# A change to a kernel

A Trainium2 kernel in raw Bass. Each change is traced through the code before it is run; then its result is given, and at the end why.

## The inputs

From the reference program:

~~~python
D_MODEL = 1024
BATCH = 1
SEQ = 256
DEPTH = 2
D_MIX = D_MODEL
D_FF = 2816
NSA_HEADS = 8
NSA_KV_GROUPS = 2
NSA_HEAD_DIM = 64
NSA_GROUP_SIZE = NSA_HEADS // NSA_KV_GROUPS
NSA_OUT = NSA_HEADS * NSA_HEAD_DIM
NSA_KV_DIM = NSA_KV_GROUPS * NSA_HEAD_DIM
CMP_BLOCK = 32
CMP_STRIDE = 16
SLC_BLOCK = 64
SLC_TOPK = 8
WINDOW = 512
Q_BLOCK = 128
POOL_WINDOWS = (2, 4, 8, 16)
POOL_GROUPS = 4
POOL_GROUP_DIM = 64
POOL_DIM = POOL_GROUPS * POOL_GROUP_DIM
GLA_HEADS = 4
GLA_KEY_DIM = 32
GLA_VAL_DIM = 64
GLA_GATE_RANK = 16
GLA_TAU = 16.0
GLA_CHUNK = 64
GLA_QK = GLA_HEADS * GLA_KEY_DIM
GLA_OUT = GLA_HEADS * GLA_VAL_DIM
IN_SPLITS = (NSA_OUT, NSA_KV_DIM, NSA_KV_DIM, NSA_KV_DIM, NSA_KV_DIM, NSA_KV_DIM, NSA_KV_DIM,
             3 * NSA_HEADS, POOL_DIM, GLA_QK, GLA_QK, GLA_OUT, GLA_GATE_RANK, GLA_OUT)
D_IN = NSA_OUT + 6 * NSA_KV_DIM + 3 * NSA_HEADS + POOL_DIM + 2 * GLA_QK + 2 * GLA_OUT + GLA_GATE_RANK
ALPHA = (2.0 * DEPTH) ** 0.25
LN_EPS = 1e-5
def setup_inputs(seed=0):
    out = dict(first_inputs(seed))
    for name, value in second_inputs(seed + 1).items():
        if name != "x":
            out[name + "_2"] = value
    return out
def setup_inputs(seed=0):
    import zlib
    import numpy as np
    out = dict(_drawn_inputs(seed))
    spreads = {}
    factors = {'cmp_pe': 3.684,
     'gla_ba': 3.363,
     'gla_norm_g': 3.501,
     'ada_b_2': 2.834,
     'ln_mix_b_2': 3.331,
     'ln_ffn_g_2': 8.388,
     'ln_ffn_b_2': 9.415,
     'mlstm_conv_b_2': 4.379,
     'mlstm_norm_w_2': 35.122,
     'mlstm_skip_2': 42.294,
     's5_lambda_re_2': 64.0,
     's5_lambda_im_2': 54.36,
     's5_b_re_2': 47.824,
     's5_b_im_2': 63.448,
     's5_c_re_2': 63.232,
     's5_c_im_2': 49.792,
     's5_log_dt_2': 40.752,
     's5_b_glu_2': 23.86,
     'ln_mix_g_2': 3.007}
    for name, (base, spread) in spreads.items():
        noise = np.random.default_rng([zlib.crc32(name.encode()), seed]).standard_normal(out[name].shape)
        drawn = base * np.exp(spread * noise) if base else spread * noise
        out[name] = __import__('jax').numpy.asarray(drawn.astype(out[name].dtype))
    for name, factor in factors.items():
        out[name] = (out[name] * factor).astype(out[name].dtype)
    return out
~~~

## The kernel

This version passes the check below. Parts that the changes do not touch are left out, as marked.

~~~python
from contextlib import ExitStack
import numpy as np
import concourse.bass as bass
from concourse import mybir
F32 = mybir.dt.float32
F32R = mybir.dt.float32r
U32 = mybir.dt.uint32
ALU = mybir.AluOpType
ACT = mybir.ActivationFunctionType
AX_X = mybir.AxisListType.X
P = 128
SEQ = 256
NT = SEQ // P
D = 1024
KD = D // P
DEPTH = 2
D_FF = 2816
CHUNK = 512
# ... lines 19 to 26 left out
HEADS, HD, GROUPS = 8, 64, 2
REP = HEADS // GROUPS
# ... lines 29 to 31 left out
GLA_H, GLA_K, GLA_V, GLA_CHUNK, GLA_TAU = 4, 32, 64, 64, 16.0
# ... lines 33 to 46 left out
SLOTS = 4
SLOT = KD * CHUNK
# ... lines 49 to 81 left out
    at, cols, start = {}, [], 0
    for name, a in parts.items():
        a = np.asarray(a, np.float32)
        at[name] = (start, a.shape[1])
# ... lines 86 to 90 left out
        self.sem, self.value = sem, 0
# ... lines 92 to 96 left out
class Events:
    def __init__(self, sem, names):
        self.sem, self.names = sem, list(names)
        self.at = {n: i + 1 for i, n in enumerate(self.names)}
        assert len(self.at) == len(self.names)
        self.made = 0
    def inc(self, name, rep=0):
        assert self.at[name] + rep * len(self.names) == self.made + 1, (name, self.names[self.made % len(self.names)])
        self.made += 1
        return self.sem, 1
    def after(self, name, rep=0):
        return self.sem, rep * len(self.names) + self.at[name]
class Panel:
    def __init__(self, slot, landed, over, before):
        self.slot, self.landed, self.over, self.before = slot, landed, over, before
class Ring:
    def __init__(self, freed):
        self.freed, self.uses, self.landed = freed, [0] * (SLOTS + 1), [[0, 0] for _ in range(SLOTS + 1)]
        self.over, self.next = [[None, None] for _ in range(SLOTS + 1)], 0
    def take(self, slot=None, dmas=1, over=None):
        if slot is None:
            slot = self.next
            self.next = (slot + 1) % SLOTS
        self.landed[slot][0] += 16 * dmas
        if over is None:
            self.uses[slot] += 1
            over = self.freed[slot], self.uses[slot]
        before, self.over[slot] = self.over[slot], [over, over]
        return Panel(slot, self.landed[slot][0], over, [b for i, b in enumerate(before) if b is not None and b not in before[:i]])
    def take_place(self, place, over):
        slot, at = divmod(place, 2)
        self.landed[slot][at] += 16
        before, self.over[slot][at] = self.over[slot][at], over
# ... lines 130 to 132 left out
        self.place, self.landed, self.before = place, landed, before
TAIL = SLOTS
# ... lines 135 to 142 left out
HALF = SLOT // 2
UPPERS = 3
STAGES = ["ffn0", "ln0", "mix0", "ln1", "ffn1", "ln2", "ffn2", "ln3", "mix1", "ln4", "ffn3", "ln5",
          "mlstm", "ln6", "ffn4", "ln7", "s5", "ln8", "moe", "ln9"]
def build_program(nc, A, out, const_at, upto=None):
    stages = STAGES if upto is None else STAGES[:STAGES.index(upto) + 1]
    with ExitStack() as ctx:
        program(nc, A, out, const_at, stages, ctx)
def program(nc, A, out, const_at, stages, ctx):
    def sb(name, shape, dt=F32):
        return ctx.enter_context(nc.sbuf_tensor(name, shape, dt))
    def sem(name):
        return ctx.enter_context(nc.semaphore(name))
    psum = ctx.enter_context(nc.psum_tensor("psum", [P, 8, 512], F32))
# ... lines 157 to 170 left out
    cols_b = sb("cols_b", [P, 110])
# ... lines 172 to 181 left out
    ada_gb = sb("ada_gb", [8, CHUNK])
    over = sb("over", [1, 1], mybir.dt.int32)
# ... lines 184 to 189 left out
    places = (("ring", [P, SLOTS, SLOT]), ("tail", [P, HALF]), ("xT", [P, KD, SEQ]), ("z", [P, NT, D]), ("arena", [P, ARENA]))
    with ExitStack() as named:
        ring, tail, xT, z, arena = (named.enter_context(nc.sbuf_tensor(n, shape, F32)) for n, shape in places)
    ring_r, tail_r, xT_r, z_r, arena_r = (sb(n + "_r", shape, F32R) for n, shape in places)
    class Carve:
        def __init__(self, start=0, end=ARENA, of=None):
            self.at, self.end, self.of = start, end, arena if of is None else of
        def take(self, *dims, parts=P):
            n = int(np.prod(dims))
            v = self.of[0:parts, self.at:self.at + n]
            self.at += n
            assert self.at <= self.end, (self.at, self.end)
            if len(dims) == 1:
                return v
            names = "abcd"[:len(dims)]
            return v.rearrange(f"p ({' '.join(names)}) -> p {' '.join(names)}", **dict(zip(names[1:], dims[1:])))
    cv = Carve()
# ... lines 207 to 223 left out
    acc_done = sem("acc_done")
# ... lines 225 to 247 left out
    mixP = Events(sem("mix_pe"), ["ga", "gqk", "pre", "gv", "gr", "q0", "q1", "kdT", "at", "kskw", "dS", "vs", "vwgl", "kcvc",
                                  "gla0", "gla1", "s0", "s1", "cmp1", "t0", "t1", "v0", "s2", "v1", "s3", "cmp2", "sc",
                                  "t2", "u", "s4", "v2", "pool1", "t3", "pool2", "v3", "s5", "pcT", "oC", "t4", "oc0",
                                  "v4", "t5", "oc1", "wo0"])
    mixA = Events(sem("mix_act"), ["ga", "abs", "ex", "ln1", "eb", "enb", "ekd", "sr", "q0", "q1", "kdT", "kskw", "vs", "vw",
                                   "gates", "sq0", "sq1", "ss_std", "e0", "e1", "pT0", "pT1", "g1", "e2", "e3", "pT2",
                                   "pc_exp", "u", "pool1", "pT3", "e4", "pool2", "pcT", "oC", "oT0", "pT4", "e5", "pT5",
                                   "oT1"])
# ... lines 256 to 261 stand in the diff
    mlP = Events(sem("ml_pe"), [f"in{j}" for j in range(9)] + ["reps"] + [f"in{j}" for j in range(9, 16)] +
                 ["gates", "v0", "v1", "gsel"] + [f"v{j}" for j in range(2, 8)] + ["F"] + [f"q{j}" for j in six] +
                 ["abc", "q6", "q7", "S0", "S1", "T0", "T1"] + [f"n{j}" for j in eight] + [f"h{i}" for i in turned] +
                 ["wo0", "wo1", "wo2"])
    mlA = Events(sem("ml_act"), ["up0", "up1", "xh0", "xh1"] + [n for j in eight for n in (f"up{j + 2}", f"in{j}")] +
# ... lines 267 to 269 left out
    mlV = Events(sem("ml_dve"), ["lo0", "xl0", "xl1", "lo1", "bd_v", "spread"] +
# ... lines 271 to 275 left out
    mlG = Events(sem("ml_pool"), ["zeros"] + [f"y{i}" for i in turned])
# ... lines 277 to 305 left out
    def s5_dve_order():
# ... lines 307 to 315 left out
        return names + ["xl0", f"y{KD - 2}", "low0", f"y{KD - 1}", "xl1", "low1", "bias_low"] + [f"low{i}" for i in range(2, 8)]
    s5P = Events(sem("s5_pe"), [f"bt{i}" for i in range(4)] + s5_pe_order() +
                 ["gate00", "gate01", "val00", "val01", "gate10", "val10", "gate11", "val11"])
    s5A = Events(sem("s5_act"), ["dt", "mag", "abs", "cos", "mag2"] + [f"bt{i}" for i in range(4)] + s5_act_order() +
                 ["ones", "bias", "up0", "up1", "up2", "gelu1", "xh1", "up3", "sig00", "sig01"] +
                 [f"up{i}" for i in range(4, 8)] + ["sig10", "sig11"])
    s5V = Events(sem("s5_dve"), ["lam_dt", "turn", "b_wide", "b_next"] + s5_dve_order())
    s5G = Events(sem("s5_pool"), ["ct_clear"] + [n for k in range(KD) for n in (f"x{2 * k}", f"x{2 * k + 1}", f"c{k}")])
    rg = Ring(ring_freed)
    PN = {}
    def plan_ffn(key):
        base = FFN_HALVES * (5 if key == "moe" else key)
        for i in range(FFN_HALVES):
            PN[key, i] = rg.take_place(PLACE_OF[i], (halves_used, base + i + 1))
        PN[key, "upper"] = [rg.take(slot, dmas=0, over=(halves_used, base + FFN_HALVES)) for slot in (3, TAIL)]
        rg.next = 2
    STRIDE = {}
    for st in stages:
        if st.startswith("ffn"):
# ... lines 335 to 340 stand in the diff
                PN["mix", l, "in", i] = rg.take(i % 3, dmas=HEADS if i == Q_PANEL else 1, over=mixP.after(PANEL_END[i], l))
            PN["mix", l, "out", 0] = rg.take(1, dmas=GROUPS + 1, over=mixP.after("wo0", l))
            PN["mix", l, "out", 1] = rg.take(2, dmas=GROUPS + 1, over=(acc_done, 1 + l))
        elif st == "mlstm":
            for i in range(8):
                PN["ml", "in", i] = rg.take(i % 3, over=mlP.after(f"in{2 * i + 1}"))
            PN["ml", "upper"] = [rg.take(slot, dmas=0, over=mlP.after("in15")) for slot in (3, TAIL)]
            rg.next = 0
            for name, slot, last_use in (("bd", 0, "q7"), ("s", 2, "h00")):
                PN["ml", "scratch_" + name] = rg.take(slot, dmas=0, over=mlP.after(last_use))
            for i, slot in enumerate((3, 0, 1, 2)):
                PN["ml", "out", i] = rg.take(slot, over=mlP.after(f"wo{i}") if i < 3 else (acc_done, 3))
        elif st == "s5":
            for name in "sx":
                PN["s5", "scratch_" + name] = rg.take(dmas=0, over=s5P.after("y7") if name == "x" else s5G.after(f"x{S5_UNITS - 1}"))
            for i in range(4):
                PN["s5", "glu", i] = rg.take(i, over=s5P.after(("gate01", "val01", "gate11", "val11")[i]))
        elif st == "moe":
            MOE_BEFORE = [list(o) for o in rg.over]
            before = [list(n) for n in rg.landed]
            plan_ffn("moe")
            STRIDE["landed"] = [[b - a for a, b in zip(was, now)] for was, now in zip(before, rg.landed)]
            for i in range(PLACES):
                sem_, n = rg.over[i // 2][i % 2]
                PN["moe", i].before = sem_, n - FFN_HALVES
    def slot_of(pn):
        return tail if pn.slot == TAIL else ring[:, pn.slot, :]
    def landed(pn):
        return ring_landed[pn.slot], pn.landed
    def landed_half(pn, e=None):
        slot, at = divmod(pn.place, 2)
        n = pn.landed if e is None else e * STRIDE["landed"][slot][at] + pn.landed
        return (ring_landed, half_landed)[at][slot], n
    def place(pn, of=None):
        slot, at = divmod(pn.place, 2)
        return (ring if of is None else of)[:, slot, at * HALF:(at + 1) * HALF]
    def panel(pn, k, w, first=0):
        return slot_of(pn)[:, first:first + k * w].rearrange("p (k w) -> p k w", w=w)
    def load_panel(sp, pn, pieces):
        for freed, n in pn.before:
            sp.wait_ge(freed, n)
        for dst, src in pieces:
            sp.dma_start(dst, src).then_inc(ring_landed[pn.slot], 16)
    def load_half(sp, pn, src, e=None):
        if pn.before is not None:
            freed, n = pn.before
            sp.wait_ge(freed, n if e is None else e * FFN_HALVES + n)
# ... lines 388 to 418 left out
    def mix_params_sp(sp):
        def load(dst, src):
            load_param(sp, mix_params_landed, NMIX, dst, src)
        ada_b = A["ada_b_2"].rearrange("l (v r n) -> l v r n", v=6, n=CHUNK)
# ... lines 423 to 442 left out
    def columns_act(act):
        act.wait_ge(param_cols, 4)
        act.copy(cols_a[:, :], psum[:, 0, 0:120]).then_inc(param_ready, 1)
        act.copy(cols_b[:, :], psum[:, 1, 0:110]).then_inc(param_ready, 1)
        act.copy(lam[:, :], psum[:, 2, 0:96]).then_inc(param_ready, 1)
        act.copy(pe_col[:, :, :], psum[:, 3, 0:4 * CMP_BLOCK].rearrange("p (v j) -> p v j", v=4)).then_inc(param_ready, 1)
        act.wait_ge(param_ready, 4)
        act.activation(cond[:, :], cols_b[:, 96:104], ACT.Silu).then_inc(param_ready, 1)
# ... lines 451 to 486 left out
    def copy_xT_act(act, q, t):
        for b in range(2):
# ... lines 489 to 492 left out
            act.copy(dst, psum[:, i, :].rearrange("p (k n) -> p k n", k=4)).then_inc(xT_ready, 1)
# ... lines 494 to 511 left out
    def split_xT_dve(dve, q, t):
        for b in range(2):
# ... lines 514 to 516 left out
            dve.tensor_tensor(xT_r[:, part[0], part[1]], psum[:, i, :].rearrange("p (k n) -> p k n", k=4),
                              xh[:, t, part[0], :], ALU.subtract).then_inc(xl_ready, 1)
    def split_u_act(act, n, t):
        act.wait_ge(xT_ready, 4 * (7 if n == 0 else 9) + 2 * (t + 1))
        act.copy(xh[:, t, :, :], xT[:, :, t * P:(t + 1) * P]).then_inc(xh_ready, 1)
    def split_u_dve(dve, n, t):
        part = slice(t * P, (t + 1) * P)
        dve.wait_ge(xh_ready, NT * n + t + 1)
        dve.tensor_tensor(xT_r[:, :, part], xT[:, :, part], xh[:, t, :, :], ALU.subtract).then_inc(xl_ready, 2)
# ... lines 526 to 605 left out
    cv = Carve(of=arena_r)
    hT = cv.take(FT, SEQ)
    hTl = cv.take(FT, SEQ)
    cv = Carve(cv.at)
# ... lines 610 to 614 left out
    cv = Carve(ada_w_end - 2 * HALF)
# ... lines 616 to 622 left out
    xh = z_r[:, :, :].rearrange("p t (k n) -> p t k n", k=KD)
    upper = [ring_r[:, 3, 0:HALF], ring_r[:, 3, HALF:], tail_r[:, :]]
    cv = Carve(of=arena_r)
# ... lines 626 to 629 left out
    cv = Carve(cv.at)
    pick = cv.take(NT, P)
    spread = cv.take(NT, P)
    cv = Carve(cv.at, of=arena_r)
# ... lines 634 to 637 left out
    class Pass:
# ... lines 639 to 658 left out
        def before(self, g, lag=2):
# ... lines 660 to 682 left out
    def ffn_pe(pe, r):
# ... lines 684 to 689 left out
        def half_up(i):
            kind, c, j = half_of(i)
            low = place(PN[key, i], ring_r)
# ... lines 693 to 697 left out
            low = low.rearrange("p (k n) -> p k n", n=w)
# ... lines 699 to 753 left out
        def last_halves():
            q = [q for q in FFN_OF if FFN_OF[q] == r.n][0]
            last = range(FFN_HALVES - UPPERS, FFN_HALVES)
            for t in range(tiles):
                for i in last:
# ... lines 759 to 762 left out
                    low = place(PN[key, i], ring_r).rearrange("p (f n) -> p f n", n=D)
# ... lines 764 to 774 left out
        def half_down(i):
            f0 = half_of(i)[1]
            low = place(PN[key, i], ring_r)
            pe.wait_ge(lower_ready, r.halves + (i + 1))
            up_ = upper[i % UPPERS].rearrange("p (f n) -> p f n", n=D)
            low = low.rearrange("p (f n) -> p f n", n=D)
# ... lines 781 to 856 left out
    def upper_act(act, r, i):
        act.wait_ge(*landed_half(PN[r.key, i], r.e))
        before = PN[r.key, "upper"][i // 2].before if r.e is None and i < UPPERS else []
# ... lines 860 to 864 left out
        act.copy(upper[i % UPPERS], place(PN[r.key, i])).then_inc(upper_ready, 1)
    def lower_dve(dve, r, i):
        raw, low = place(PN[r.key, i]), place(PN[r.key, i], ring_r)
        dve.wait_ge(upper_ready, r.halves + (i + 1))
        dve.tensor_tensor(low, raw, upper[i % UPPERS], ALU.subtract).then_inc(lower_ready, 1)
# ... lines 870 to 912 left out
    def ffn_dve(dve, step, r):
        tiles = r.tiles
        def hidden(c):
# ... lines 916 to 918 left out
            for t in range(tiles):
                g = tiles * c + t
                v = r.before(g)
                if v is not None:
# ... lines 923 to 926 left out
        def lower_h(c):
            nf = CHUNKS[c][1] // P
            for t in range(tiles):
                part = slice(4 * c, 4 * c + nf), slice(t * P, (t + 1) * P)
                dve.wait_ge(hT_ready, r.first + (tiles * c + t + 1))
                dve.tensor_tensor(r.hTl[:, part[0], part[1]],
                                  r.banks(c, t)[0][:, 0:nf * P].rearrange("p (f n) -> p f n", f=nf),
                                  r.hT[:, part[0], part[1]], ALU.subtract).then_inc(hL_ready, 1)
        has_mod = r.n is not None and r.n < 4
        for i in range(FFN_HALVES):
            if i == UP_HALVES - 1 and r.e is None:
                lower_h(NC - 2)
            if i + 2 < FFN_HALVES:
                if i > 0 or r.n is None:
                    lower_dve(dve, r, i + 2)
            elif r.e is not None:
                with dve.If(r.e < EXPERTS - 1):
                    lower_dve(dve, r.next(), i + 2 - FFN_HALVES)
            if i - 1 in GATE_END and GATE_END[i - 1] > 0 or i == UP_HALVES + 1:
                c = GATE_END[i - 1] - 1 if i - 1 in GATE_END else NC - 1
                if i != UP_HALVES - 1 or r.e is not None:
# ... lines 948 to 971 left out
    def ada(dve, step, n, c, j):
# ... lines 973 to 978 left out
        sums = ada_acc[:, j * (CHUNK // 2):(j + 1) * (CHUNK // 2)]
# ... lines 980 to 990 left out
    def mod_out(dve, n, c, sums):
# ... lines 992 to 1000 left out
        else:
            bias = cols_b[:, l * 48 + a * 4:l * 48 + a * 4 + 4]
            dve.scalar_tensor_tensor(mod_col[:, l, v, part * 4:part * 4 + 4], sums[:, 0:4],
                                     1.0 if v in (1, 4) else 0.0, bias, ALU.add, ALU.add).then_inc(mod_ready, 1)
    def load_ada(pool, i):
        l, a = divmod(i, 12)
        for j in range(2):
            if i > 0:
                pool.wait_ge(ada_ready, 2 * i - 1 + j)
            c0 = a * CHUNK + j * (CHUNK // 2)
            pool.dma_start(ada_w[:, j, :, :], rows(A["ada_w_2"][l])[:, :, c0:c0 + CHUNK // 2]).then_inc(ada_landed[j], 16)
    def gate_pool(pool, n):
        for c in range(NC):
# ... lines 1014 to 1020 left out
            if v in (2, 5):
                j = 2 * (2 * l + v // 3) + part
                pool.wait_ge(mod_ready, i + 1)
                pool.dma_start(gate_dram[j // 2:j // 2 + 1, part * CHUNK:(part + 1) * CHUNK],
                               gate_row[0:1, j % 2, :]).then_inc(gate_stored, 16)
    cv = Carve()
    qT = cv.take(REP, SEQ)
    kT = cv.take(2, SEQ)
    vv = cv.take(2, NT, P)
    gates = cv.take(NT, 3 * HEADS)
    zc = cv.take(2, 2, SEQ)
    g1 = cv.take(2, CMP_STRIDE)
    g1rep = cv.take(HEADS, CMP_STRIDE)
# ... lines 1034 to 1039 stand in the diff
    sr = cv.take(NT, GLA_H * GLA_V)
    gl_min, gl_abs, gl_b, gl_eb, gl_enb, gl_ekd = (cv.take(SEQ) for _ in range(6))
    gl_q, gl_k, gl_kd = (cv.take(SEQ) for _ in range(3))
    kdT = cv.take(NT, P)
    s_blk = cv.take(4, GLA_H * GLA_V)
# ... lines 1045 to 1048 left out
    oC = cv.take(NT, GLA_H * GLA_V)
    pooledT = cv.take(2, SEQ)
    pT = cv.take(2, 2 * CHUNK)
    p_sb = cv.take(2, 2 * CHUNK)
    pc = cv.take(NT, HEADS, CMP_STRIDE)
    pc_max = cv.take(NT * HEADS)
    pc_sum = cv.take(NT * HEADS)
    pcT = cv.take(NT, P)
    nmax = cv.take(6, HEADS)
    rsum = cv.take(6, HEADS)
    o_w = cv.take(6, HEADS)
# ... lines 1060 to 1067 stand in the diff
        w = rows(A["w_in"][l])
        for i, (c0, n) in enumerate(IN_PANELS):
            if i == 3:
                pn = PN["mix", l, "w1"]
                dst = slot_of(pn).rearrange("p (v j o) -> p v j o", v=2, o=HD)
                load_panel(sp, pn, [(dst[d * HD:(d + 1) * HD, v], A["cmp_w1"][l, v].rearrange("(j d) o -> d j o", d=HD))
                                    for v in range(2) for d in range(2)])
            pn = PN["mix", l, "in", i]
            if i == Q_PANEL:
                dst = panel(pn, KD, n).rearrange("p k (r g d) -> p k r g d", r=REP, g=GROUPS)
                src = w[:, :, 0:n].rearrange("p k (g r d) -> p k g r d", g=GROUPS, r=REP)
                load_panel(sp, pn, [(dst[:, :, r, g, :], src[:, :, g, r, :]) for r in range(REP) for g in range(GROUPS)])
            else:
                load_panel(sp, pn, [(panel(pn, KD, n), w[:, :, c0:c0 + n])])
        for i in range(2):
            pn = PN["mix", l, "out", i]
            cols = slice(i * CHUNK, (i + 1) * CHUNK)
            attended = A["w_out"][l][0:NSA, cols].rearrange("(g r d) n -> g d r n", g=GROUPS, r=REP)
            dst = panel(pn, KD, CHUNK)
            load_panel(sp, pn, [(dst[g * HD:(g + 1) * HD, 0:REP, :], attended[g]) for g in range(GROUPS)] +
                       [(dst[:, REP:KD, :], rows(A["w_out"][l])[:, REP:KD, cols])])
# ... lines 1089 to 1093 left out
    def mix_acc(t):
        first = 0 if t == 0 else 6
        return psum[:, first:first + 2, :].rearrange("p b n -> p (b n)")
    def mix_pe(pe, l, q):
        def features(dst, i, first, m):
            w = IN_PANELS[i][1]
            pe.wait_ge(*landed(pn[i]))
            for k in range(KD):
                mm = pe.matmul(dst, panel(pn[i], KD, w)[:, k, first:first + m], xT[:, k, :], start=k == 0, stop=k == KD - 1)
            return mm
        def tokens(dst, i, first, m, t):
            w = IN_PANELS[i][1]
            pe.wait_ge(*landed(pn[i]))
            for k in range(KD):
                mm = pe.matmul(dst, xT[:, k, t * P:(t + 1) * P], panel(pn[i], KD, w)[:, k, first:first + m],
# ... lines 1109 to 1126 left out
        def turn_p(i):
            t, b, r0, nr, nk, at = unit(i)
            pe.wait_ge(*mixV.after(f"p{i}", l))
            for g in range(GROUPS):
                for j in range(nr):
                    for kt in range(t + 1):
                        from_, to = g * CHUNK + j * nk + kt * P, kt * nr * P + j * P
                        mm = pe.transpose(bank(at + g)[:, to:to + P], p_sb[:, i % 2, from_:from_ + P], ident)
            mm.then_inc(*mixP.inc(f"t{i}", l))
        def values(i):
# ... lines 1137 to 1140 left out
            for kt in range(t + 1):
                for g in range(GROUPS):
                    from_ = g * CHUNK + kt * nr * P
                    mm = pe.matmul(bank(1 + 2 * t)[group_rows(g), cols], vv[:, b, kt, g * HD:(g + 1) * HD],
                                   pT[:, i % 2, from_:from_ + nr * P], start=i == 0, stop=True, skip_group_check=True)
            return mm
        def compressed(t):
            for r in range(REP):
                mm = pe.matmul(bank(1 + 2 * t)[:, r * P:(r + 1) * P], vblk[:, r, :, :].rearrange("p g d -> p (g d)"),
# ... lines 1150 to 1161 stand in the diff
        pe.wait_ge(xT_ready, 4 * q + 2)
        tokens(half(4, 0), 0, 256, 256, 0)
        tokens(half(5, 0), 1, 16, 256, 0)
        turn_x(pe, q, 1)
        wait_xT(pe, q)
# ... lines 1167 to 1173 left out
        for r in range(REP):
# ... lines 1175 to 1193 left out
        for n, dst in enumerate((half(5, 1), half(4, 0), half(5, 0))):
# ... lines 1195 to 1222 left out
        w1 = PN["mix", l, "w1"]
        pe.wait_ge(*landed(w1))
# ... lines 1225 to 1248 left out
        pe.wait_ge(*mixV.after("oC1", l))
        tokens(half(3, 0), 5, 0, 256, 0)
        pe.wait_ge(*mixV.after("vblk", l))
        for t in range(NT):
            for r in range(REP):
                for g in range(GROUPS):
                    at = (0 if g else SEQ) + (t * REP + r) * CMP_STRIDE
# ... lines 1256 to 1280 left out
        mm.then_inc(*mixP.inc("pool2", l))
# ... lines 1282 to 1288 left out
        for t in range(NT):
            for j in range(2):
                mm = pe.transpose(bank(2)[:, (2 * t + j) * P:(2 * t + j + 1) * P], oC[:, t, j * P:(j + 1) * P], ident)
        mm.then_inc(*mixP.inc("oC", l))
        turn_p(4)
        compressed(0)
        pe.wait_ge(*mixA.after("oT0", l))
# ... lines 1296 to 1302 left out
        pe.wait_ge(*mixA.after("oT1", l))
        mixed(1, 0, range(KD)).then_inc(*mixP.inc("wo0", l))
        mixed(1, 1, range(KD)).then_inc(acc_done, 1)
    def mix_act(act, step, l):
        act.wait_ge(*mixP.after("ga", l))
        act.copy(gaT[0:16, :], bank(0)[0:16, 0:SEQ]).then_inc(*mixA.inc("ga", l))
# ... lines 1309 to 1321 left out
        for i in range(2):
            act.wait_ge(*mixP.after(f"q{i}", l))
            act.mul(qT[:, 2 * i:2 * i + 2, :], bank(6 + i).rearrange("p (r n) -> p r n", r=2), HD ** -0.5)\
               .then_inc(*mixA.inc(f"q{i}", l))
        act.wait_ge(*mixP.after("kdT", l))
        act.copy(kdT[:, :, :], bank(5)[:, 0:256].rearrange("p (t c) -> p t c", t=NT)).then_inc(*mixA.inc("kdT", l))
        act.wait_ge(*mixP.after("kskw", l))
        act.copy(kT[:, :, :], bank(6).rearrange("p (b n) -> p b n", b=2)).then_inc(*mixA.inc("kskw", l))
        act.wait_ge(*mixP.after("vs", l))
        act.copy(vv[:, 0], bank(7)[:, 0:256].rearrange("p (t d) -> p t d", t=NT)).then_inc(*mixA.inc("vs", l))
        act.wait_ge(*mixP.after("vwgl", l))
        vwgl = bank(0).rearrange("p (t c) -> p t c", t=NT)
        act.copy(vv[:, 1], vwgl[:, :, 0:P]).then_inc(*mixA.inc("vw", l))
# ... lines 1335 to 1350 left out
        def copy_p(i):
            at = 4 + 2 * (i % 2)
            act.wait_ge(*mixP.after(f"t{i}", l))
            if i >= 2:
                act.wait_ge(*mixP.after(f"v{i - 2}", l))
# ... lines 1356 to 1372 stand in the diff
        act.activation(pc[:, :, :, :], pc[:, :, :, :], ACT.Exp).then_inc(*mixA.inc("pc_exp", l))
        act.wait_ge(*mixP.after("u", l))
        act.copy(u_sb[:, :, :], bank(3).rearrange("p (t c) -> p t c", t=NT)).then_inc(*mixA.inc("u", l))
# ... lines 1376 to 1393 stand in the diff
    def mix_dve(dve, step, l):
        def link(ins):
            ins.then_inc(*step.one())
            dve.wait_ge(*step.now())
        dve.wait_ge(mix_params_landed, NMIX[0])
# ... lines 1399 to 1401 left out
        dve.tensor_scalar(gl_min, bank(0)[:, SEQ:2 * SEQ], cols_b[:, 108 + l:109 + l], None, ALU.add)\
# ... lines 1403 to 1405 left out
        link(dve.scalar_tensor_tensor(gl_min, gl_min, 0.0, gl_abs, ALU.min, ALU.subtract))
# ... lines 1407 to 1409 left out
        dve.tensor_tensor(gl_ekd.rearrange("p (n c) -> p n c", c=GLA_CHUNK),
                          b4[:, :, GLA_CHUNK - 1:GLA_CHUNK].to_broadcast([P, 4, GLA_CHUNK]), b4, ALU.subtract)\
# ... lines 1412 to 1427 left out
        for n, (of, first) in enumerate(((5, SEQ), (4, 0), (5, 0))):
            for hh in range(GLA_H):
                part, cols = slice(hh * GLA_K, (hh + 1) * GLA_K), slice(hh * GLA_V, (hh + 1) * GLA_V)
                dS = bank(of)[part, first:first + SEQ][:, cols]
# ... lines 1432 to 1470 left out
        def copy_p(i):
# ... lines 1472 to 1474 left out
            dve.tensor_copy(pT[:, i % 2, CHUNK:2 * CHUNK], bank(5 + 2 * (i % 2))).then_inc(*mixV.inc(f"pT{i}", l))
# ... lines 1476 to 1480 left out
        for t in range(NT):
            link(dve.tensor_tensor(oC[:, t, :].rearrange("p (h d) -> p h d", d=GLA_V),
                                   bank(1 + 2 * t)[:, 0:256].rearrange("p (h d) -> p h d", d=GLA_V),
                                   ss[:, t, :].unsqueeze(2).to_broadcast([P, GLA_H, GLA_V]), ALU.mult))
            dve.tensor_tensor(oC[:, t, :], oC[:, t, :], sr[:, t, :], ALU.mult).then_inc(*mixV.inc(f"oC{t}", l))
        probs(0)
        probs(1)
# ... lines 1488 to 1493 stand in the diff
        largest(3)
        dve.wait_ge(*mixP.after("cmp2", l))
        dve.tensor_copy(kcT, bank(0)[:, 64:64 + CMP_STRIDE]).then_inc(*mixV.inc("kcT", l))
        dve.tensor_tensor(vblk[:, :, :, :].rearrange("p r g d -> p g r d"),
                          bank(0)[:, P:2 * P].rearrange("p (g d) -> p g d", g=GROUPS).unsqueeze(2)
# ... lines 1499 to 1504 stand in the diff
            first = 0 if g else SEQ
            ins = dve.tensor_tensor(
                pc[:, :, g * REP:(g + 1) * REP, :],
                bank(2 * g)[:, first:first + P].rearrange("p (t r n) -> p t r n", t=NT, r=REP),
                const("cmp_bias").rearrange("p (t n) -> p t n", t=NT).unsqueeze(2).to_broadcast([P, NT, REP, CMP_STRIDE]),
# ... lines 1510 to 1514 left out
        dve.tensor_tensor(pcf, pcf, pc_max.unsqueeze(2).to_broadcast([P, NT * HEADS, CMP_STRIDE]), ALU.subtract)\
# ... lines 1516 to 1524 left out
        link(dve.reciprocal(pc_sum, pc_sum))
        each = pc_sum.rearrange("p (t g r) -> p t g r", t=NT, g=GROUPS)
        link(dve.tensor_tensor(each, each, gate[:, :, 0, :, :], ALU.mult))
        dve.tensor_tensor(pcf, pcf, pc_sum.unsqueeze(2).to_broadcast([P, NT * HEADS, CMP_STRIDE]), ALU.mult)\
# ... lines 1529 to 1539 stand in the diff
        pool.wait_ge(mix_params_landed, NMIX[0])
        pool.tensor_copy(mask_r, const("causal"))
        pool.tensor_copy(ident_r, ident)
        pool.memset(g1[:, :, :], 0.0).then_inc(*mixG.inc("zeros", l))
        pool.wait_ge(*mixA.after("sr", l))
        pool.tensor_tensor(sr[:, :, :], sr[:, :, :], gla_norm[:, l, :].unsqueeze(1).to_broadcast([P, NT, GLA_H * GLA_V]),
                           ALU.mult).then_inc(*mixG.inc("sr", l))
    cv = Carve()
# ... lines 1548 to 1585 left out
    def mlstm_sp(sp):
        w = rows(A["mlstm_w_in_2"][0])
        for i in range(8):
            pn = PN["ml", "in", i]
            load_panel(sp, pn, [(panel(pn, KD, CHUNK), w[:, :, i * CHUNK:(i + 1) * CHUNK])])
        for i in range(4):
            pn = PN["ml", "out", i]
            load_panel(sp, pn, [(panel(pn, 4, D), rows(A["mlstm_w_out_2"][0])[:, 4 * i:4 * i + 4, :])])
    ml_upper = [ring_r[:, 3, c0:c0 + HALF].rearrange("p (k n) -> p k n", k=KD) for c0 in (0, HALF)]
    ml_xh = tail_r[:, :].rearrange("p (k n) -> p k n", k=KD)
    def ml_half(j, of=None):
        w = (ring if of is None else of)[:, PN["ml", "in", j // 2].slot, :].rearrange("p (k n) -> p k n", k=KD)
        return w[:, :, (j % 2) * 2 * P:(j % 2 + 1) * 2 * P]
    def ml_upper_act(act, j):
        if j % 2 == 0:
            act.wait_ge(*landed(PN["ml", "in", j // 2]))
        if j < 2:
            for b in PN["ml", "upper"][0].before:
# ... lines 1604 to 1606 left out
        act.copy(ml_upper[j % 2], ml_half(j)).then_inc(*mlA.inc(f"up{j}"))
    def ml_lower_dve(dve, j):
        dve.wait_ge(*mlA.after(f"up{j}"))
        dve.tensor_tensor(ml_half(j, ring_r), ml_half(j), ml_upper[j % 2], ALU.subtract).then_inc(*mlV.inc(f"lo{j}"))
    def ml_split_act(act):
        act.wait_ge(xT_ready, 4 * (6 + 1))
        for b in PN["ml", "upper"][1].before:
            act.wait_ge(*b)
        for b in range(2):
            part = slice(4 * b, 4 * b + 4)
            act.copy(ml_xh[:, part, :], xT[:, part, :]).then_inc(*mlA.inc(f"xh{b}"))
    def ml_split_dve(dve):
        for b in range(2):
            part = slice(4 * b, 4 * b + 4)
            dve.wait_ge(*mlA.after(f"xh{b}"))
            dve.tensor_tensor(xT_r[:, part, :], xT[:, part, :], ml_xh[:, part, :], ALU.subtract)\
               .then_inc(*mlV.inc(f"xl{b}"))
    def mlstm_pe(pe):
# ... lines 1625 to 1640 left out
        for j in range(2 * NP2):
            dst = fill_bank(f"in{j}")
            pe.wait_ge(*mlV.after(f"lo{j}"))
            low = ml_half(j, ring_r)
            for i in range(2):
                cols, dst_i = slice(i * P, (i + 1) * P), dst[:, i * SEQ:(i + 1) * SEQ]
                for k in range(KD):
                    if j == 0 and i == 0 and k % 4 == 0:
                        pe.wait_ge(*mlA.after(f"xh{k // 4}"))
                    pe.matmul(dst_i, low[:, k, cols], ml_xh[:, k, :], start=k == 0, stop=False)
                    pe.matmul(dst_i, ml_upper[j % 2][:, k, cols], ml_xh[:, k, :], start=False, stop=False)
                for k in range(KD):
                    if j == 0 and i == 0 and k % 4 == 0:
                        pe.wait_ge(*mlV.after(f"xl{k // 4}"))
                    mm = pe.matmul(dst_i, ml_upper[j % 2][:, k, cols], xT_r[:, k, :], start=False, stop=k == KD - 1)
# ... lines 1656 to 1739 left out
        def mixed_out(t, i):
            pn = PN["ml", "out", i]
            pe.wait_ge(*landed(pn))
# ... lines 1743 to 1762 left out
        mixed_out(1, 3).then_inc(acc_done, 1)
    def mlstm_act(act, step):
# ... lines 1765 to 1768 left out
        for j in range(NP2):
            ml_upper_act(act, j + 2)
            act.copy(xm[:, 2 * j:2 * j + 2, :], out_of(j, f"in{j}", j)).then_inc(*mlA.inc(f"in{j}"))
# ... lines 1772 to 1781 left out
        act.copy(gate_parts, bank(4)[:, 0:SEQ]).then_inc(*mlA.inc("parts"))
# ... lines 1783 to 1788 left out
        for j in range(NP2):
            act.copy(ml_q[:, 2 * j:2 * j + 2, :], out_of(j, f"q{j}", j)).then_inc(*mlA.inc(f"q{j}"))
# ... lines 1791 to 1798 left out
        for t in range(NT):
            act.wait_ge(*mlP.after(f"T{t}"))
            act.copy(sdT[t], ml_turned(t)).then_inc(*mlA.inc(f"T{t}"))
# ... lines 1802 to 1965 left out
    cv = Carve()
    rot = cv.take(2, 2, QUAD, PAIRS)
    glu_xh = Carve(cv.at, of=arena_r).take(KD, SEQ)
    cv = Carve(2 * HALF)
# ... lines 1970 to 1990 left out
    cv = Carve(ada_w_end)
    lam_dt, turn, l_mag, l_sin, l_cos, l_abs, l_kr, l_ki, l_den, l_t1, l_t2, l_mag2, l_lr, l_kr2, l_ki2 = (
        cv.take(S5_T) for _ in range(15))
# ... lines 1994 to 2009 left out
    def s5_discrete_dve(dve, step):
# ... lines 2011 to 2017 left out
        dve.tensor_tensor(turn, l_t1, l_t2, ALU.subtract).then_inc(*s5V.inc("turn"))
# ... lines 2019 to 2050 left out
        ins = dve.tensor_tensor(wide[:, part, :, :, :], b_t1.unsqueeze(2).to_broadcast([P, S5_T, 2, S5_H]), own, ALU.mult)
# ... lines 2052 to 2069 left out
    def s5_sp(sp):
        sp.wait_ge(halves_used, 5 * FFN_HALVES)
        for i, part in enumerate(("re", "im")):
            src = A[f"s5_c_{part}_2"][0].rearrange("(t g) h p -> (g h) t p", g=KD)
            for copy in range(2):
                sp.dma_start(c_nat[:, i, :, copy * S5_P:(copy + 1) * S5_P], src).then_inc(c_landed, 16)
# ... lines 2076 to 2083 left out
    def s5_pool(pool, step):
# ... lines 2085 to 2089 left out
        for n in range(S5_UNITS):
# ... lines 2091 to 2105 left out
            pool.tensor_tensor(after[:, 1:3], after[:, 1:3], c_part, ALU.subtract).then_inc(*s5G.inc(f"c{k}"))
    def s5_act(act, step):
# ... lines 2108 to 2146 left out
        def copy_kernel(k):
            act.wait_ge(*s5P.after(f"kb{k}"))
            act.copy(kernel_0[:, k % 2, :], bank(7)[:, SEQ:SEQ + P]).then_inc(*s5A.inc(f"kc{k}"))
# ... lines 2150 to 2170 left out
        act.copy(glu_ones, ones[0:1, :]).then_inc(*s5A.inc("ones"))
        act.wait_ge(bias_landed, 16)
        act.copy(bias_hi, z_row[0:1, :]).then_inc(*s5A.inc("bias"))
# ... lines 2174 to 2185 left out
    def gelu(act, half):
# ... lines 2187 to 2189 left out
        act.activation(xT[:, part, :], xT[:, part, :], ACT.Gelu_apprx_tanh).then_inc(*s5A.inc(f"gelu{half}"))
        act.wait_ge(*s5A.after(f"gelu{half}"))
        act.copy(glu_xh[:, part, :], xT[:, part, :]).then_inc(*s5A.inc(f"xh{half}"))
# ... lines 2193 to 2197 left out
    def glu_upper_act(act, i, freed):
        if freed is not None:
            act.wait_ge(*freed)
        act.wait_ge(*landed(PN["s5", "glu", i // 2]))
        act.copy(glu_high(i), glu_place(i, ring)).then_inc(*s5A.inc(f"up{i}"))
    def glu_lower_dve(dve, i):
        dve.wait_ge(*s5A.after(f"up{i}"))
        dve.tensor_tensor(glu_place(i, ring_r), glu_place(i, ring), glu_high(i), ALU.subtract).then_inc(*s5V.inc(f"low{i}"))
# ... lines 2206 to 2209 left out
    def s5_dve(dve, step):
# ... lines 2211 to 2218 left out
        def angle(k):
            dve.wait_ge(*s5A.after(f"phase{k}"))
            dve.scalar_tensor_tensor(phase, whole, ROUND, phase, ALU.subtract, ALU.subtract).then_inc(*s5V.inc(f"angle{k}"))
# ... lines 2222 to 2226 left out
        for n in range(S5_UNITS):
# ... lines 2228 to 2238 left out
            dve.tensor_tensor(bu[:, 0], cosines[:, 1], bu[:, 0], ALU.subtract).then_inc(*s5V.inc(f"in{n}"))
# ... lines 2240 to 2252 left out
        def low_x(half):
            part = slice(KD // 2 * half, KD // 2 * (half + 1))
            dve.wait_ge(*s5A.after(f"xh{half}"))
            dve.tensor_tensor(xT_r[:, part, :], xT[:, part, :], glu_xh[:, part, :], ALU.subtract).then_inc(*s5V.inc(f"xl{half}"))
# ... lines 2257 to 2263 left out
        dve.tensor_tensor(bias_low, z_row[0:1, :], bias_hi, ALU.subtract).then_inc(*s5V.inc("bias_low"))
# ... lines 2265 to 2300 left out
    def s5_pe(pe):
# ... lines 2302 to 2373 left out
        def value(p, t, half, x_low, w_low, first=False):
            of = xT_r if x_low else glu_xh
# ... lines 2376 to 2406 left out
        for p, tiles in ((1, (0, 1)), (2, (0,)), (3, (0,)), (2, (1,)), (3, (1,))):
            for t in tiles:
# ... lines 2409 to 2412 left out
                for half in range(2):
                    pe.wait_ge(*s5V.after(f"low{2 * p + half}"))
# ... lines 2415 to 2440 left out
    def route_dve(dve, step):
# ... lines 2442 to 2464 left out
        dve.tensor_tensor(r_e, r_v2, r_v1, ALU.subtract).then_inc(routed, 1)
# ... lines 2466 to 2472 left out
        dve.tensor_scalar(over[:, :], r_total[0:1, 0, :], float(P), None, ALU.is_gt).then_inc(over_ready, 1)
# ... lines 2474 to 2528 left out
    def gathered_act(act, e, parts=(0, 1)):
        for part in parts:
            act.wait_ge(xu_ready, 2 * e + part + 1)
            act.copy(xg[:, 4 * part:4 * part + 4, :], xu[:, 4 * part:4 * part + 4, :]).then_inc(xgh_ready, 1)
    def gathered_lower_dve(dve, e, parts=(0, 1)):
        for part in parts:
            ks = slice(4 * part, 4 * part + 4)
# ... lines 2536 to 2554 left out
    def lower_y_dve(dve, e, half):
        cols = slice(half * 512, (half + 1) * 512)
        dve.wait_ge(half_copied, 2 * e + (half + 1))
        dve.tensor_tensor(y_low[:, cols], acc(0, half), y_part[:, cols], ALU.subtract).then_inc(half_lowered, 1)
# ... lines 2559 to 2564 left out
    def copy_spread(act, e):
        act.wait_ge(spread_turned, e + 1)
        act.copy(scatter, bank(6)[:, 0:NT * P]).then_inc(spread_copied, 1)
# ... lines 2568 to 2574 left out
    def expert_act(act, e):
        r = Pass("moe", 1, e)
        ffn_act(act, r)
        for half in range(2):
            act.wait_ge(*((half_done, e + 1) if half == 0 else (halves_used, r.halves + FFN_HALVES)))
            act.copy(y_part[:, half * 512:(half + 1) * 512], acc(0, half)).then_inc(half_copied, 1)
# ... lines 2581 to 2662 left out
        for st, earlier, later in zip(stages, [""] + stages, stages[1:] + [""]):
# ... lines 2664 to 2732 left out
        for st, earlier, later in zip(stages, [""] + stages, stages[1:] + [""]):
# ... lines 2734 to 2803 left out
        for st, earlier, later in zip(stages, [""] + stages, stages[1:] + [""]):
# ... lines 2805 to 2857 left out
~~~

## The check

Each version is built for the chip and then run in the instruction-level simulator with its race detector on. The run must end, and the outputs must be finite and agree with the reference within bounds. A version can fail by a data race, a semaphore race, a deadlock, NaN or inf, wrong values, a read of memory that it has not written, or a refusal by the build. The simulator fills memory that was never written with NaN and refuses most reads of bytes that still belong to an earlier tile.

## Change 1, to the kernel above

~~~diff
--- before.py
+++ after.py
@@ -256,6 +256,9 @@
     mixV = Events(sem("mix_dve"), ["gqk", "gl_v", "gl_b", "gl_dd", "gv", "gl_kd", "at", "s_blk", "zc", "ss", "m0", "m1", "oC0",
                                    "oC1", "p0", "p1", "pT0", "pT1", "m2", "g1rep", "m3", "kcT", "vblk", "p2", "pc_bias",
                                    "pc_sub", "pT2", "p3", "pc", "m4", "pT3", "p4", "m5", "pT4", "p5", "pT5"])
+    outH = Events(sem("mix_out_high"), [f"w{i}" for i in range(4)])
+    outL = Events(sem("mix_out_low"), [f"w{i}" for i in range(4)])
+    mixedL = Events(sem("mix_mixed_low"), ["pool2", "oC", "oT0", "oT1"])
     mixG = Events(sem("mix_pool"), ["zeros", "sr"])
     eight = range(8)
     turned = [f"{t}{i}" for t in range(NT) for i in range(4)]
@@ -335,6 +338,7 @@
             plan_ffn(int(st[3:]))
         elif st.startswith("mix"):
             l = int(st[3:])
+            PN["mix", l, "upper"] = rg.take(TAIL, dmas=0, over=(acc_done, 1 + l))
             for i in range(len(IN_PANELS)):
                 if i == 3:
                     PN["mix", l, "w1"] = rg.take(3, dmas=4, over=mixP.after("cmp1", l))
@@ -1034,6 +1038,7 @@
     kcT = cv.take(CMP_STRIDE)
     vblk = cv.take(REP, GROUPS, HD)
     u_sb = cv.take(NT, 256)
+    out_at = cv.at
     gqk = cv.take(2, SEQ)
     gv = cv.take(NT, GLA_H * GLA_V)
     gaT = cv.take(SEQ)
@@ -1060,8 +1065,25 @@
     cv = Carve(cv.at, of=arena_r)
     mask_r = cv.take(2 * P)
     ident_r = cv.take(P)
-    oT = xT
     UNITS = [(0, 0, 0, REP), (0, 1, 0, REP)] + [(1, b, r, 2) for b in range(2) for r in (0, 2)]
+    out_upper = [arena_r[:, out_at + j * HALF:out_at + (j + 1) * HALF].rearrange("p (k n) -> p k n", n=CHUNK) for j in range(3)] + \
+                [tail_r[:, :].rearrange("p (k n) -> p k n", n=CHUNK)]
+    def out_half(l, j, of=None):
+        slot = (ring if of is None else of)[:, PN["mix", l, "out", j // 2].slot, (j % 2) * HALF:(j % 2 + 1) * HALF]
+        return slot.rearrange("p (k n) -> p k n", n=CHUNK)
+    def out_high_act(act, l, j):
+        act.wait_ge(*landed(PN["mix", l, "out", j // 2]))
+        if j < 3:
+            act.wait_ge(*mixP.after("gla1", l))
+            act.wait_ge(*mixV.after("oC1", l))
+        else:
+            for b in PN["mix", l, "upper"].before:
+                act.wait_ge(*b)
+            act.wait_ge(*mixP.after("u", l))
+        act.copy(out_upper[j], out_half(l, j)).then_inc(*outH.inc(f"w{j}", l))
+    def out_low_dve(dve, l, j):
+        dve.wait_ge(*outH.after(f"w{j}", l))
+        dve.tensor_tensor(out_half(l, j, ring_r), out_half(l, j), out_upper[j], ALU.subtract).then_inc(*outL.inc(f"w{j}", l))
     def bank(i):
         return psum[:, i, :]
     def mix_sp(sp, l):
@@ -1150,12 +1172,16 @@
                                pcT[:, t, :], start=False, stop=True, skip_group_check=True)
             mm.then_inc(*mixP.inc(f"oc{t}", l))
         def mixed(t, i, ks):
-            po = PN["mix", l, "out", i]
-            if ks[0] == 0:
-                pe.wait_ge(*landed(po))
+            dst = mix_acc(t)[:, i * CHUNK:(i + 1) * CHUNK]
+            pe.wait_ge(*outL.after(f"w{2 * i + ks[-1] // 4}", l))
             for k in ks:
-                mm = pe.matmul(mix_acc(t)[:, i * CHUNK:(i + 1) * CHUNK], oT[:, k, t * P:(t + 1) * P],
-                               panel(po, KD, CHUNK)[:, k, :], start=k == 0, stop=k == KD - 1)
+                high, low = out_upper[2 * i + k // 4][:, k % 4, :], out_half(l, 2 * i + k // 4, ring_r)[:, k % 4, :]
+                pe.matmul(dst, xh[:, t, k, :], high, start=k == 0, stop=False)
+                pe.matmul(dst, xh[:, t, k, :], low, start=False, stop=False)
+            pe.wait_ge(*mixedL.after(f"oT{t}", l))
+            for k in ks:
+                mm = pe.matmul(dst, xT_r[:, k, t * P:(t + 1) * P], out_upper[2 * i + k // 4][:, k % 4, :],
+                               start=False, stop=k == KD - 1)
             return mm
         pn = [PN["mix", l, "in", i] for i in range(len(IN_PANELS))]
         pe.wait_ge(mix_params_landed, NMIX[0])
@@ -1356,17 +1382,19 @@
             act.copy(pT[:, i % 2, 0:CHUNK], bank(at)).then_inc(*mixA.inc(f"pT{i}", l))
         def copy_o(t):
             act.wait_ge(*mixP.after(f"oc{t}", l))
-            act.copy(oT[:, 0:REP, t * P:(t + 1) * P], bank(1 + 2 * t).rearrange("p (r n) -> p r n", r=REP))\
+            act.copy(xh[:, t, 0:REP, :], bank(1 + 2 * t).rearrange("p (r n) -> p r n", r=REP))\
                .then_inc(*mixA.inc(f"oT{t}", l))
         exps(0)
         exps(1)
         copy_p(0)
         copy_p(1)
+        out_high_act(act, l, 0)
         act.wait_ge(*mixP.after("cmp1", l))
         act.wait_ge(*mixG.after("zeros", l))
         act.activation(g1[:, :, 0:N_CMP], bank(0)[:, 0:2 * CMP_STRIDE].rearrange("p (v n) -> p v n", v=2)[:, :, 0:N_CMP],
                        ACT.Gelu_apprx_tanh).then_inc(*mixA.inc("g1", l))
         exps(2)
+        out_high_act(act, l, 1)
         exps(3)
         copy_p(2)
         act.wait_ge(*mixV.after("pc_sub", l))
@@ -1376,18 +1404,20 @@
         act.wait_ge(*mixP.after("pool1", l))
         act.copy(pooledT[:, :, :], bank(0).rearrange("p (i n) -> p i n", i=2)).then_inc(*mixA.inc("pool1", l))
         copy_p(3)
+        out_high_act(act, l, 2)
         exps(4)
         act.wait_ge(*mixP.after("pool2", l))
         for i in range(2):
-            ins = act.mul(oT[:, 4 + i, :], bank(0)[:, i * SEQ:(i + 1) * SEQ], cols_b[:, 104 + 2 * l + i:105 + 2 * l + i])
+            ins = act.mul(xh[:, :, 4 + i, :], bank(0)[:, i * SEQ:(i + 1) * SEQ].rearrange("p (t n) -> p t n", t=NT), cols_b[:, 104 + 2 * l + i:105 + 2 * l + i])
         ins.then_inc(*mixA.inc("pool2", l))
         act.wait_ge(*mixP.after("pcT", l))
         act.copy(pcT[:, :, :], bank(2)[:, 0:256].rearrange("p (t c) -> p t c", t=NT)).then_inc(*mixA.inc("pcT", l))
         act.wait_ge(*mixP.after("oC", l))
-        act.copy(oT[:, 6:8, :].rearrange("p j (t n) -> p t j n", t=NT), bank(2).rearrange("p (t j n) -> p t j n", t=NT, j=2))\
+        act.copy(xh[:, :, 6:8, :], bank(2).rearrange("p (t j n) -> p t j n", t=NT, j=2))\
            .then_inc(*mixA.inc("oC", l))
         copy_o(0)
         copy_p(4)
+        out_high_act(act, l, 3)
         exps(5)
         copy_p(5)
         copy_o(1)
@@ -1488,6 +1518,7 @@
         copy_p(0)
         copy_p(1)
         largest(2)
+        out_low_dve(dve, l, 0)
         dve.wait_ge(*mixA.after("g1", l))
         dve.tensor_copy(g1rep[:, :, :], g1[:, 1, :].unsqueeze(1).to_broadcast([P, HEADS, CMP_STRIDE]))\
            .then_inc(*mixV.inc("g1rep", l))
@@ -1499,6 +1530,7 @@
                           .to_broadcast([P, GROUPS, REP, HD]),
                           const("head_rows").rearrange("p (g r) -> p g r", g=GROUPS).unsqueeze(3)
                           .to_broadcast([P, GROUPS, REP, HD]), ALU.mult).then_inc(*mixV.inc("vblk", l))
+        out_low_dve(dve, l, 1)
         probs(2)
         dve.wait_ge(*mixP.after("sc", l))
         for g in range(GROUPS):
@@ -1529,11 +1561,29 @@
            .then_inc(*mixV.inc("pc", l))
         largest(4)
         copy_p(3)
+        out_low_dve(dve, l, 2)
         probs(4)
         largest(5)
+        dve.wait_ge(*mixA.after("pool2", l))
+        for i in range(2):
+            ins = dve.scalar_tensor_tensor(xT_r[:, 4 + i, :].rearrange("p (t n) -> p t n", t=NT),
+                                           bank(0)[:, i * SEQ:(i + 1) * SEQ].rearrange("p (t n) -> p t n", t=NT),
+                                           cols_b[:, 104 + 2 * l + i:105 + 2 * l + i], xh[:, :, 4 + i, :], ALU.mult, ALU.subtract)
+        ins.then_inc(*mixedL.inc("pool2", l))
+        dve.wait_ge(*mixA.after("oC", l))
+        dve.tensor_tensor(xT_r[:, 6:8, :].rearrange("p j (t n) -> p t j n", t=NT),
+                          bank(2).rearrange("p (t j n) -> p t j n", t=NT, j=2), xh[:, :, 6:8, :], ALU.subtract)\
+           .then_inc(*mixedL.inc("oC", l))
+        def low_o(t):
+            dve.wait_ge(*mixA.after(f"oT{t}", l))
+            dve.tensor_tensor(xT_r[:, 0:REP, t * P:(t + 1) * P], bank(1 + 2 * t).rearrange("p (r n) -> p r n", r=REP),
+                              xh[:, t, 0:REP, :], ALU.subtract).then_inc(*mixedL.inc(f"oT{t}", l))
+        low_o(0)
         copy_p(4)
         probs(5)
+        out_low_dve(dve, l, 3)
         copy_p(5)
+        low_o(1)
     def mix_pool(pool, step, l):
         pool.memset(s_blk[:, :, :], 0.0)
         pool.memset(at_sb[:, :, :, :], 0.0)
~~~

### Trace

1. Hunks in order.
 - Events: `outH`, `outL` (w0..w3) and `mixedL` (pool2, oC, oT0, oT1), three new semaphores.
 - Plan: `PN["mix", l, "upper"]` takes TAIL with no DMA, over `(acc_done, 1 + l)`.
 - Carve: `out_at` is marked after `u_sb`.
 - Helpers: `oT = xT` goes; `out_upper` is three HALF pieces of `arena_r` plus the tail. `out_high_act` copies and `out_low_dve` subtracts in place in ring slots 1 and 2.
 - `mixed`: one fp32 product becomes three fp32r products, with waits on `outL` and `mixedL`.
 - `mix_act`: results go to `xh` (the bytes of z); four `out_high_act` calls.
 - `mix_dve`: four `out_low_dve` calls, and new reads of banks 0, 2, 1 and 3 that write `xT_r`.

2. Event counts. `outH` and `outL` are made in order 0, 1, 2, 3 on ACT and DVE. `mixedL` is made pool2, oC, oT0, oT1. With rep 1 the targets are 5..8. Each semaphore has one incrementing engine. The assertions in `Events.inc` hold.

3. Does `out_upper` overwrite live arena bytes? HALF = 8*512/2 = 2048, so three pieces cover 6144 columns from `out_at`. The printed carves are gqk 512, gv 512, gaT 256, sr 512, six gl 1536, three gl 768, kdT 256, s_blk 1024, together 5376. The four lines before `oC` are left out and must supply 768 for the pieces to end before it; they should include `at_sb`, a four-dimensional tile. The printed buffers serve the GLA part, and the writer waits `mixP.after("gla1")` and `mixV.after("oC1")`. The last printed reader of `sr` is the oC multiplication, which carries that second event. No conflict is shown; the total cannot be formed.

4. Tail. For j = 3 ACT waits every entry of `PN[..., "upper"].before`, which is the earlier ffn's halves_used value. The next ffn's upper inherits `(acc_done, 1 + l)`, met after `mixed(1, 1, ...)`, the last reader. In `take`, an explicit slot leaves `self.next` alone and `dmas=0` leaves the landed count alone. The lifetime closes.

5. Ring halves. `out_high_act` waits for the panel's full landed count; `out_low_dve` waits for `outH` and then subtracts elementwise in place. Slot 1 is released by `wo0`, attached to `mixed(1, 0, range(KD))`; slot 2 by `acc_done`. PE waits `outL.after(f"w{2 * i + ks[-1] // 4}")`: for i = 0 and all k, w1, hence w0 too; for i = 1, w3. Both pieces are covered.

6. Can the new waits close a cycle? ACT high 0 needs out 0 in slot 1, behind the end of input panel 4. `PANEL_END` is left out; nothing printed puts that end behind g1. ACT high 2 needs slot 2, released by its previous panel, and follows the u copy. DVE waits mixA pool2, oC and oT0 after p4 and m5. ACT needs m4 for exps(4), then PE events pool2, pcT, oC and oc0. PE needs p4 for turn_p(4), which DVE has already issued. DVE w3 follows p5, which needs e5; ACT needs m5 for that, made before the new waits. No cycle appears.

7. New values. The first loop gives xh*high + xh*low, the second xT_r*high. With high and low of both operands, only low*low is dropped. `start=k == 0` is on the first product alone, and the last product carries the stop at k = 7. For the pooled rows DVE computes `bank(0) * col - xh`, matching ACT's scaled write. The views are [P, 2, 128] on both sides. DVE takes one PSUM tensor there; `xh` is SBUF. The operands are legal.

8. SBUF ordering on xh and xT_r. ACT writes `xh` after pool2, oC and oc events, after the turning of x. DVE writes `xT_r` only after the matching ACT event. The last printed projection from xT is panel 5, whose event u precedes pool2. PE has mixA oT0 before the t = 0 products, and `mixedL.after("oT0")` before reading `xT_r`. These accesses are ordered.

9. PSUM lifetimes, bank 0. DVE now reads it: `bank(0)[:, i * SEQ:(i + 1) * SEQ]`, after `mixA.after("pool2")`. Until this change ACT's read was the last one, and PE's wait on mixA oT0 covered it, because ACT increments pool2 before oT0. What orders PE's next write to bank 0 behind the DVE read?
 `mix_acc(0)` is banks 0 and 1, so `mixed(0, 0, ...)` writes bank 0. In the new body the first products, with start at k = 0, are issued after `outL` w1 at most. On DVE, w1 is made just after vblk, well before the pool2 low read. The wait `mixedL.after("oT0")` stands after the whole first loop, so it guards xT_r only. The ACT wait says nothing about this DVE read.

10. Could another PE wait supply the order? Unchanged lines cannot name `mixedL` or `outL`. After the new DVE reads, the next mixV event is pT4 from copy_p(4); m5 and p4 are earlier. Only a PE wait on pT4 or later, which values(4) would need, helps. The lines after `pe.wait_ge(*mixA.after("oT0", l))` are left out, so whether `mixed(0, 0, ...)` precedes values(4) is not printed. That wait is what the t = 0 output projection needs; values(4) reads pT and vv and writes bank 3. Its place suggests the projection comes directly behind it, before pT4 is consumed.

11. Bank 1. DVE `low_o(0)` reads bank 1, and `mixed(0, 1, ...)` writes it. With k up to 7 it waits w3, made after low_o(0), so it is ordered. A call with only k 0..3 would wait w2, made before low_o(0), and would share the fault. Bank 3 for `low_o(1)` is apart from mix_acc(1), banks 6 and 7. Bank 2 has no printed later write in this stage.

12. Consequence at bank 0. PE can write while DVE has yet to read, or is reading. The Trainium skill's PSUM page says the hardware does not arbitrate two engines on one bank and quadrant, and that a semaphore must guard the bank. The DVE read stands behind only mixA pool2, and DVE may trail ACT, since its later reads wait for oC and oT0.

13. Weighing. Counts, tail, ring and dataflow close. The first expected failure is the unordered pair of DVE's read of bank 0 and PE's opening fp32r products of `mixed(0, 0, ...)`, since the guard on DVE's results sits after those products. The reservation is the unprinted place of values(4): if it comes first, pT4 orders the pair. The forecast is a data race on PSUM bank 0.

Verdict before the run: it fails with a data race (chance of passing: 35 in 100).

### Result

The version failed with a data race.

~~~text
PsumBankConflict: PSUM bank conflict (core 0): PE WRITE(psum) and the earlier DVE READ(psum) both use PSUM bank 0, partitions 0-31, and nothing orders them: the earlier instruction is DVE instruction #262 and engine PE is only synchronized with DVE instructions through #259.
Prior Instruction I-4055 : DVE TensorScalarPtr out=[dt.float32r@xT_r_set+1280:[[2048, 128], [1, 256]]] in=[dt.float32@psum_set+256:[[4096, 128], [1, 256]], dt.float32@cols_b_set+105:[[110, 128], [1, 1]], dt.float32r@z_r_set+640:[[2048, 128], [1024, 2], [1, 128]]] op0=AluOpType.mult reverse0=False op1=AluOpType.subtract reverse1=False apply_transpose=False is_tensor_scalar_addr=False is_scalar_tensor_tensor=True is_tensor_tensor_scan=False negate_second_output=False  update:S[mix_mixed_low]++1
Current Instruction I-8679 :  PE Matmult wait:S[mix_out_low]>=2 out=[dt.float32@psum_set:[[4096, 128], [1, 512]]] in=[dt.float32r@arena_r_set+4320:[[18480, 128], [1, 512]], dt.float32r@z_r_set:[[2048, 128], [1, 128]]] start_tensor_calc=True stop_tensor_calc=False tile_size=(128, 128) tile_position=(0, 0) 
~~~

## Trying a fix

Step 9 found this: DVE #262 is the pooled low part's i = 1 read at `psum_set+256`, and PE, synchronized only through #259, opens bank 0 behind `mix_out_low` >= 2. Moving the `mixedL` wait before the first products closes it, including step 11's partial call.

~~~diff
--- before.py
+++ after.py
@@ -1175,9 +1175,9 @@
             dst = mix_acc(t)[:, i * CHUNK:(i + 1) * CHUNK]
             pe.wait_ge(*outL.after(f"w{2 * i + ks[-1] // 4}", l))
+            pe.wait_ge(*mixedL.after(f"oT{t}", l))
             for k in ks:
                 high, low = out_upper[2 * i + k // 4][:, k % 4, :], out_half(l, 2 * i + k // 4, ring_r)[:, k % 4, :]
                 pe.matmul(dst, xh[:, t, k, :], high, start=k == 0, stop=False)
                 pe.matmul(dst, xh[:, t, k, :], low, start=False, stop=False)
-            pe.wait_ge(*mixedL.after(f"oT{t}", l))
             for k in ks:
                 mm = pe.matmul(dst, xT_r[:, k, t * P:(t + 1) * P], out_upper[2 * i + k // 4][:, k % 4, :],
~~~

For t = 0 the moved wait counts `low_o(0)`, which DVE issues after its reads of banks 0 and 2 and which itself reads bank 1, so PE's writes to banks 0 and 1 follow them. No count changes. `low_o(0)` needs oc0, made before PE's oT0 wait, so no cycle appears; t = 1 likewise needs only oc1 and earlier events. The remaining risk is a hidden fault in the second half or at the stage's end, beyond the point reached. Chance of passing: 82 in 100.

The patched version passed the check.

The run confirms that the moved wait orders both reported accesses; the patched version was not run on a chip. The patch cures the race but adds order: all `xh` products wait for `low_o(t)`. The event `pool2` would suffice for bank 0, and t = 1 had no such fault. "needs only oc1 and earlier events" is false: `low_o(1)` waits mixA oT1, which ACT makes after oc1. PE waits for oT1 before the t = 1 products too, so still no cycle follows.

## Why change 1 failed

The deciding rule, in the Trainium skill's PSUM page, is that two engines on one bank and quadrant need a semaphore order. Before the change ACT was the last reader of the pooled rows in bank 0, and PE's wait on mixA oT0 lay behind that read. On a chip the overlap raises `PSUM_COLLISION` and can give wrong data, and an early PE write would also replace the values DVE still needs.

The trace in hindsight. Step 9 decided it. A false claim stands in step 11, as told below, and in step 12, "stands behind only mixA pool2"; the read also follows `probs(4)` and `largest(5)` in DVE's FIFO queue. Its reason is false too: the later DVE waits for oC and oT0 stand behind the pool2 read and cannot delay it. Step 10 rested on left-out lines and guessed that the projection comes before pT4 is consumed; the message settles that PE is not synchronized with the read at that product. Step 3's column total stayed open on left-out lines; the sum of the printed carves, 5376, recounts. Step 11's conditional fault on bank 1, which the try's cause repeats as "step 11's partial call", overlooks a wait: once `mixed(0, 0, ...)` has run, PE has passed `mixedL.after("oT0")`, the very event of `low_o(0)`. A later `mixed(0, 1, ...)` is then ordered behind the bank 1 read even with k only 0..3. The lines with those calls are left out, but the message settles which comes first: an earlier t = 0 call would have passed that same wait, and PE would have been synchronized past #262. In the patched version the bank 1 read is ordered either way.

To carry over. When a second engine is made to read a PSUM bank that another engine used to read last, find the next write by a different engine to that bank and quadrant and check that a wait ordered behind the new read, on its event or a later one, stands before the first instruction that writes, not merely before the one that uses the reader's result.
